# A change to a kernel

A Trainium2 kernel in raw Bass. Each change is traced through the code before it is run; then its result is given, and at the end why.

## The inputs

From the reference program:

~~~python
D_MODEL = 1024
BATCH = 1
SEQ = 256
DEPTH = 2
CHUNK = 64
Q_BLOCK = 128
MEM_LEN = 256
A_HEADS = 8
A_HEAD_DIM = 64
A_LEFT_CHUNKS = 8
A_BAND = (A_LEFT_CHUNKS + 1) * CHUNK
A_REL_MIN = -(CHUNK - 1)
A_REL_MAX = 256
A_REL_SIZE = A_REL_MAX - A_REL_MIN + 1
B_HEADS = 8
B_Q_LORA = 384
B_KV_LORA = 256
B_NOPE = 64
B_ROPE = 32
B_V = 64
ROPE_BASE = 10000.0
C_HEADS = 8
C_HEAD_DIM = 64
N_BRANCHES = 3
BRANCH_WIDTH = 512
A_COLS = 3 * A_HEADS * A_HEAD_DIM
B_COLS = B_Q_LORA + B_KV_LORA + B_ROPE
C_COLS = 3 * C_HEADS * C_HEAD_DIM
GATE_COLS = N_BRANCHES * D_MODEL
IN_COLS = A_COLS + B_COLS + C_COLS + C_HEADS + GATE_COLS
XA_HEADS = 4
XA_HEAD_DIM = 128
FFN_HIDDEN = ((8 * D_MODEL // 3 + 255) // 256) * 256
LN_EPS = 1e-5
RMS_EPS = 1e-6
CTX_LEN = 256
GRID_W = 64
A_WIDTH = 512
A_GROUPS = 4
CHUNK_2 = 128
B_QK_DIM = 64
B_V_DIM = 2 * B_QK_DIM
B_WIDTH = B_HEADS * B_V_DIM
QK_COLS = 2 * B_HEADS * B_QK_DIM
ROPE_THETA = 10000.0
C_WIDTH = 512
CONV_W = 3
N_BRANCH = 3
A_U = 0
def setup_inputs(seed=0):
    out = dict(first_inputs(seed))
    for name, value in second_inputs(seed + 1).items():
        if name != "x":
            out[name + "_2"] = value
    return out
def setup_inputs(seed=0):
    import zlib
    import numpy as np
    out = dict(_drawn_inputs(seed))
    spreads = {}
    factors = {'b_gate': 8.0,
     'b_q_norm': 8.0,
     'b_kv_norm': 8.0,
     'norm1_g_2': 4.497,
     'norm2_g_2': 18.791,
     'sgu_ln_g_2': 49.944,
     'sgu_b_2': 49.648,
     'q_norm_g_2': 29.551,
     'k_norm_g_2': 34.774,
     'lam_q1_2': 3.299,
     'lam_k1_2': 200.0,
     'lam_q2_2': 6.346,
     'lam_k2_2': 200.0,
     'subln_g_2': 200.0,
     'ffn_conv_b_2': 20.447}
    for name, (base, spread) in spreads.items():
        noise = np.random.default_rng([zlib.crc32(name.encode()), seed]).standard_normal(out[name].shape)
        drawn = base * np.exp(spread * noise) if base else spread * noise
        out[name] = __import__('jax').numpy.asarray(drawn.astype(out[name].dtype))
    for name, factor in factors.items():
        out[name] = (out[name] * factor).astype(out[name].dtype)
    return out
~~~

## The kernel

This version passes the check below. Parts that the changes do not touch are left out, as marked.

~~~python
from collections import Counter
from contextlib import ExitStack, contextmanager
import concourse.bass as bass
from concourse import mybir
F32, F32R, I32, BF16 = mybir.dt.float32, mybir.dt.float32r, mybir.dt.int32, mybir.dt.bfloat16
ALU, ACT, AX = mybir.AluOpType, mybir.ActivationFunctionType, mybir.AxisListType
P, D, T, L = 128, 1024, 256, 2
KD = D // P
CH = 512
SLOTS, UNIT = 4, 1024
FFN = 2816
NCH = FFN // 256
# ... lines 13 to 17 left out
QL, KVL, NH = 384, 256, 8
# ... lines 19 to 21 left out
P2 = dict(norm1=0, norm2=8, sgu_g=16, q_g=20, k_g=21, sub_g=22, conv=23, ffn_conv=35, ada_b=211)
NP2 = 259
# ... lines 24 to 38 left out
    def next(self, sem, n=1, view=""):
        self.seen[(sem.name, view)] += n
        return self.value((sem.name, view))
    def ahead(self, sem, n=1, view=""):
        value = self.next(sem, n, view)
        self.seen[(sem.name, view)] -= n
        return value
    def skip(self, sem, n=1, view=""):
        self.seen[(sem.name, view)] += n
    @contextmanager
    def loop(self, count):
        me = (self.name, self.n)
        self.n += 1
        before = Counter(self.seen)
        with self.eng.Fori(0, count) as i:
            self.loops.append((i, self.strides.get(me, {})))
            yield i
            self.loops.pop()
        per = {k: v - before[k] for k, v in self.seen.items() if v != before[k]}
        self.found[me] = per
        for k, v in per.items():
            self.seen[k] = before[k] + v * count
def at(start, n):
    return slice(start, start + n) if isinstance(start, int) else bass.ds(start, n)
def build(nc, a, strides):
    found = {}
    with ExitStack() as ctx:
        def sb(name, words, dt=F32, parts=P):
            return ctx.enter_context(nc.sbuf_tensor(name, [parts, words], dt))
        x = sb("x", KD * T)
        in_hi, in_lo = sb("in_hi", KD * T, F32R), sb("in_lo", KD * T, F32R)
        Z = sb("Z", 72 * T)
        br_hi, br_lo = sb("br_hi", 16 * T, F32R), sb("br_lo", 16 * T, F32R)
        raw = [sb(f"raw{i}", UNIT) for i in range(SLOTS)]
# ... lines 73 to 75 left out
        probs = sb("probs", 4 * CH)
        ytok = sb("ytok", 2 * T)
        c1, c2 = sb("c1", NC1), sb("c2", NC2 + 4)
        cosE, sinE = sb("cosE", T), sb("sinE", T)
        par1_all, par1 = sb("par1_all", L * NP1), sb("par1", NP1)
        par2_all, par2 = sb("par2_all", L * NP2), sb("par2", NP2)
        mods_all, mod = sb("mods_all", L * 48 * 2), sb("mod", 48)
        mscale = sb("mscale", 16)
        silc = sb("silc", 16)
        small = sb("small", 256)
# ... lines 86 to 90 left out
        lin = ctx.enter_context(nc.psum_tensor("lin", [P, 2, 2 * CH], F32))
        aux = ctx.enter_context(nc.psum_tensor("aux", [P, 4, CH], F32))
        def sem(name):
            return ctx.enter_context(nc.semaphore(name))
        raw_free = sem("raw_free")
        hi_ready = sem("hi_ready")
        lo_ready = sem("lo_ready")
        units_used = sem("units_used")
        x_ready = sem("x_ready")
        x_hi = sem("x_hi")
        inputs_ready = sem("inputs_ready")
# ... lines 102 to 109 left out
        proj_ready = sem("proj_ready")
# ... lines 111 to 158 left out
        yb_norm = sem("yb_norm")
        yb_trans = sem("yb_trans")
        yb_hi = sem("yb_hi")
# ... lines 162 to 167 stand in the diff
        c_landed = sem("c_landed")
        pos_landed = sem("pos_landed")
        zconst_landed = sem("zconst_landed")
        rope_ang = sem("rope_ang")
        rope_sin = sem("rope_sin")
        setup_done = sem("setup_done")
        landed = [ctx.enter_context(nc.semaphore(f"landed{i}")) for i in range(SLOTS)]
        lin_free = [ctx.enter_context(nc.semaphore(f"lin_free{i}")) for i in range(2)]
        def zt(i, n=1):
            return Z[:, i * T:(i + n) * T]
# ... lines 178 to 188 left out
        def chunk_units(unit, view, k, kn, kper, c, width=CH):
            for j in range(0, kn, kper):
                unit(view[:, at(k + j, kper), at(c, width)])
# ... lines 192 to 194 left out
        def ffn_units(unit, loop, gu, down, l):
# ... lines 196 to 204 left out
                down_pair(2 * i)
                gate_up(2 * i + 2)
                down_pair(2 * i + 1)
# ... lines 208 to 214 stand in the diff
            chunk_units(unit, w_in1, k, KD, 2, B_COL)
            chunk_units(unit, w_in1, k, KD, 4, B_COL + CH, 160)
            for j in range(3):
                chunk_units(unit, w_in1, k, KD, 2, C_COL + j * CH)
            chunk_units(unit, w_in1, k, KD, 4, F_COL, NH)
            for j in range(4):
# ... lines 221 to 226 stand in the diff
                    chunk_units(unit, w_in1, k, KD, 2, d * CH + (GATE_COL + n * D))
                    chunk_units(unit, wbr, l * 12 + n * 4, 4, 1, d * CH)
            wide_units(unit, kview(a["w_mix_out"]), k, KD)
            for j in range(2):
                chunk_units(unit, kview(a["xa_w_kv"]), k, KD, 2, j * CH)
            chunk_units(unit, kview(a["xa_w_q"]), k, KD, 2, 0)
            wide_units(unit, kview(a["xa_w_o"]), l * 4, 4)
            ffn_units(unit, loop, gu1, kview(a["ffn_w_down"]), l)
        def second_units(unit, loop, l):
# ... lines 236 to 242 left out
            with loop(2) as d:
                for n, (k0, kn, kper) in enumerate(br):
                    chunk_units(unit, w_in2, k, KD, 2, d * CH + (GATE2_COL + n * D))
                    chunk_units(unit, mix, l * 24 + k0, kn, kper, d * CH)
            wide_units(unit, mix, l * 24, KD)
            ffn_units(unit, loop, gu2, kview(a["ffn_down_2"]), l)
# ... lines 249 to 270 stand in the diff
            def load(src):
                slot = n[0] % SLOTS
                n[0] += 1
                dst = raw[slot][:, 0:src.free_size()].rearrange("p (k c) -> p k c", k=src.shape[1])
                sp.dma_start(dst, src).then_inc(landed[slot], 16)
            ada = kview(a["ada_w_2"])
            def load_ada(src):
# ... lines 278 to 303 stand in the diff
                n[0] += 1
# ... lines 305 to 311 stand in the diff
            n = [0]
            ident, ones = c1[:, 0:128], c1[:, 128:256]
            def tile(buf, i, n=1):
                return buf[:, i * T:(i + n) * T]
# ... lines 316 to 321 stand in the diff
                pe.matmul(out, wh, xh, start=start, stop=False, skip_group_check=True)
                pe.matmul(out, wh, xl, start=False, stop=False, skip_group_check=True)
                return pe.matmul(out, wl, xh, start=False, stop=stop, skip_group_check=True)
            def feature_chunk(p, kn, kper, base=0, src=None, width=CH, tiles=((0, P), (P, P), (2 * P, P), (3 * P, P))):
                xh, xl = src or (in_hi, in_lo)
                pe.wait_ge(lin_free[p], t.next(lin_free[p]))
                for k0 in range(0, kn, kper):
# ... lines 329 to 334 left out
                    mm.then_inc(units_used, 1)
# ... lines 336 to 339 left out
            def token_chunk(p, src=None):
                xh, xl = src or (in_hi, in_lo)
                pe.wait_ge(lin_free[p], t.next(lin_free[p]))
# ... lines 343 to 366 left out
            def ffn():
# ... lines 368 to 370 left out
                def down(hp):
                    pe.wait_ge(hid_lo, t.next(hid_lo))
                    for k in range(2):
# ... lines 374 to 378 left out
                        mm.then_inc(units_used, 1)
# ... lines 380 to 386 left out
                for k in range(2):
                    for half in range(2):
# ... lines 389 to 393 left out
                        mm.then_inc(units_used, 1)
            def merge(bases, kns, ready, n):
                with t.loop(2):
                    for br in range(3):
                        feature_chunk(0, KD, 2)
# ... lines 399 to 405 stand in the diff
                        pe.wait_ge(bias_landed, t.ahead(bias_landed, 32))
                        pe.wait_ge(rope_done, t.ahead(rope_done))
                        pe.wait_ge(ftok_read, t.ahead(ftok_read))
                    pe.wait_ge(staged, t.next(staged))
                    for s in range(2):
                        for tt in range(2):
                            out = aux[:, s, tt * T:(tt + 1) * T]
                            mm = pe.matmul(out, q_st[0:rows, s * T + tt * P:s * T + (tt + 1) * P],
                                           k_st[0:rows, s * 2 * T:s * 2 * T + T], start=True, stop=not rel)
                            if rel:
                                mm = pe.matmul(out, c1[:, C1["flip"]:C1["flip"] + P],
# ... lines 417 to 422 stand in the diff
                        pe.wait_ge(exp_done, t.next(exp_done))
                        for tt in range(2):
                            for kt in range(2):
# ... lines 426 to 431 stand in the diff
                    values(pair, 1, vbase, dv)
                    pe.wait_ge(y_tok_ready, t.next(y_tok_ready))
                    w = 2 * dv // P
# ... lines 435 to 448 left out
            def first_layer():
                pe.wait_ge(inputs_ready, t.next(inputs_ready))
# ... lines 451 to 502 left out
                pe.wait_ge(lin_free[0], t.next(lin_free[0]))
                pe.wait_ge(lin_free[1], t.next(lin_free[1]))
# ... lines 505 to 523 left out
                head_pairs(4, 64, 8, 64, True)
                t.skip(bias_landed, 32)
                t.skip(rope_done)
                t.skip(ftok_read)
                head_pairs(4, 96, 34, 64)
                head_pairs(4, 64, 46, 64)
                merge((0, 4, 8), (4, 4, 4), y_lo_done, 1)
                pe.wait_ge(inputs_ready, t.next(inputs_ready))
                wide(KD, (in_hi, in_lo))
                pe.wait_ge(inputs_ready, t.next(inputs_ready))
                feature_chunk(1, KD, 2, 0, (br_hi, br_lo))
                feature_mean(aux[:, 3, 0:T], x, resid_ready, mean_ready)
                token_chunk(0, (br_hi, br_lo))
# ... lines 537 to 543 stand in the diff
                feature_mean(aux[:, 3, T:2 * T], zt(32, 8), sq_ready, var_ready)
                pe.wait_ge(inputs_ready, t.next(inputs_ready))
                ffn()
                feature_mean(lin[:, 0, 0:T], x, resid_ready, mean_ready)
                feature_mean(lin[:, 0, T:2 * T], zt(32, 8), sq_ready, var_ready)
            def qk_norm_tiles(rotate):
                with t.loop(4):
                    pe.wait_ge(qk_sq, t.next(qk_sq))
                    pe.matmul(aux[:, 2, :], c2[:, C2["blk"]:C2["blk"] + P], probs[:, 0:CH],
                              start=True, stop=True).then_inc(qk_ss, 1)
                    if rotate:
                        pe.wait_ge(qk_norm, t.next(qk_norm))
                        pe.matmul(aux[:, 3, :], c2[:, C2["perm"]:C2["perm"] + P], probs[:, CH:2 * CH],
                                  start=True, stop=True).then_inc(qk_swap, 1)
# ... lines 558 to 578 left out
            def second_layer(kts, rotate):
# ... lines 580 to 591 left out
                pe.wait_ge(lin_free[1], t.next(lin_free[1]))
# ... lines 593 to 602 left out
                pe.wait_ge(lin_free[0], t.next(lin_free[0]))
                pe.wait_ge(lin_free[1], t.next(lin_free[1]))
# ... lines 605 to 611 left out
                pe.wait_ge(inputs_ready, t.next(inputs_ready))
                wide(KD, (in_hi, in_lo))
                feature_mean(aux[:, 3, 0:T], zt(0, 8), sq_ready, var_ready)
                pe.wait_ge(inputs_ready, t.next(inputs_ready))
# ... lines 616 to 637 stand in the diff
            feature_chunk(0, KD, 2)
            feature_chunk(1, KD, 2)
# ... lines 640 to 649 stand in the diff
        def _(act):
            t = Count(act, "act", strides, found)
            n = [0]
            def hi_parts(count):
                for _ in range(count):
                    slot = n[0] % SLOTS
                    n[0] += 1
                    act.wait_ge(landed[slot], t.next(landed[slot], 16))
                    act.wait_ge(units_used, t.next(units_used))
                    act.activation(whi[slot][:, :], raw[slot][:, :], ACT.Copy).then_inc(hi_ready, 1)
            def chunk_done(units):
                hi_parts(units)
                act.wait_ge(units_used, t.next(units_used, units, "done"))
# ... lines 663 to 665 left out
            def evacuate(p, units, dst, src=None, func=ACT.Copy):
                chunk_done(units)
                act.activation(dst, lin[:, p, :] if src is None else src, func).then_inc(lin_free[p], 1)
            def input_hi(dst, src):
                act.wait_ge(x_ready, t.next(x_ready))
                act.activation(dst, src, ACT.Copy).then_inc(x_hi, 1)
            def root(dst, src, done, scale, e):
                act.activation(dst, src, ACT.Sqrt, bias=eps[0:dst.shape[0], e:e + 1], scale=scale).then_inc(done, 1)
# ... lines 674 to 680 left out
            def head_pairs(pairs, masked):
                with t.loop(pairs):
                    for s in range(2):
                        act.wait_ge(maxed, t.next(maxed))
                        for tt in range(2):
                            c, o = 2 * s + tt, slice(s * CH + tt * T, s * CH + (tt + 1) * T)
                            act.activation(probs[:, o], probs[:, o] if masked else aux[:, s, tt * T:(tt + 1) * T], ACT.Exp,
                                           bias=small[:, 132 + c:133 + c], accum_out=small[:, 136 + c:137 + c])
                        act.drain().then_inc(exp_done, 1)
                    for s in range(2):
                        act.wait_ge(trans_done, t.next(trans_done))
                        act.activation(probs[:, (2 + s) * CH:(3 + s) * CH], aux[:, 2, :], ACT.Copy).then_inc(pt_ready, 1)
            def gates(bias):
                with t.loop(2):
                    if bias:
                        act.wait_ge(gate_bias, t.next(gate_bias))
                    for br in range(3):
                        chunk_done(4)
                        if bias:
                            for j in range(4):
                                i = act.activation(zt(4 * br + j), lin[:, 0, j * T:(j + 1) * T], ACT.Sigmoid,
                                                   bias=gbias[:, 4 * br + j:4 * br + j + 1])
# ... lines 703 to 724 left out
            def first_layer(l):
                for tt in range(2):
                    src = a["rel"][at(l * NH, NH), :]
                    win = bass.AP(src.tensor, src.offset + (129 - tt * P), [[1, P], [2 * T, NH], [1, T]])
                    act.dma_start(zt(50 + tt * NH, NH).rearrange("p (h t) -> p h t", h=NH), win).then_inc(bias_landed, 16)
# ... lines 730 to 746 left out
                act.activation(small[:, 64:80], small[:, 48:64], ACT.Exp, scale=-1.0)
                act.drain()
                act.activation(small[:, 80:96], small[:, 64:80], ACT.Ln, bias=eps[:, 2:3]).then_inc(f_log, 1)
                for half in range(2):
# ... lines 751 to 757 stand in the diff
                                   ACT.Copy).then_inc(lin_free[0], 1)
# ... lines 759 to 764 stand in the diff
                act.wait_ge(mem_landed, t.next(mem_landed, 16))
                act.activation(br_hi[:, 0:8 * T], zt(20, 8), ACT.Copy).then_inc(x_hi, 1)
# ... lines 767 to 772 left out
                act.drain().then_inc(proj_ready, 1)
# ... lines 774 to 788 left out
            def qk_norm_tiles(first):
                with t.loop(4) as i:
                    act.activation(probs[:, 0:CH], zdyn(i * 2 + first, 2), ACT.Square).then_inc(qk_sq, 1)
                    act.wait_ge(qk_ss, t.next(qk_ss))
                    root(q_st[:, :], aux[:, 2, :], qk_std, 1.0 / 64, 1)
                    act.wait_ge(qk_done, t.next(qk_done))
# ... lines 795 to 797 left out
            def diff_heads(kts):
                with t.loop(4):
                    for s in range(2):
                        for tt in range(2):
                            act.wait_ge(maxed, t.next(maxed))
                            for m in range(2):
                                act.activation(probs[:, m * CH:m * CH + kts * P], aux[:, m, 0:kts * P], ACT.Exp,
                                               bias=small[:, 132 + m:133 + m], accum_out=small[:, 136 + m:137 + m])
# ... lines 806 to 809 left out
            def second_layer(l, kts, rotate):
# ... lines 811 to 825 left out
                act.drain().then_inc(proj_ready, 1)
# ... lines 827 to 836 left out
                act.activation(small[:, 176:192], small[:, 160:176], ACT.Sqrt, scale=2.0 ** -16).then_inc(yb_std, 1)
                act.wait_ge(yb_trans, t.next(yb_trans))
                act.activation(br_hi[:, 4 * T:12 * T], lin[:, :, :].rearrange("p a b -> p (a b)"), ACT.Copy,
                               scale=small[:, 20:21]).then_inc(yb_hi, 1)
# ... lines 841 to 847 left out
                act.wait_ge(resid2, t.next(resid2))
            for p in range(2):
# ... lines 850 to 861 stand in the diff
            evacuate(1, 4, zt(20, 4))
            evacuate(0, 4, zt(24, 4))
            evacuate(1, 4, zt(28, 4))
# ... lines 865 to 879 stand in the diff
        def _(dve):
            t = Count(dve, "dve", strides, found)
            settle = dve.drain
            def copy(dst, src):
                return dve.tensor_scalar(dst, src, 1.0, None, ALU.mult)
            def tt_(dst, a0, b0, op):
                return dve.tensor_tensor(dst, a0, b0, op)
            def skip(units):
                t.skip(units_used, units)
            def chunk_done(units):
                dve.wait_ge(units_used, t.next(units_used, units))
            def input_lo(dst, src, hi):
                dve.wait_ge(x_hi, t.next(x_hi))
                tt_(dst, src, hi.bitcast(F32), ALU.subtract).then_inc(inputs_ready, 1)
            def split(dst, src):
                hi, lo = dst
                settle().then_inc(x_ready, 1)
                input_lo(lo, src, hi)
            def pair(hi, lo, i, k):
                return hi[:, i * T:(i + k) * T], lo[:, i * T:(i + k) * T]
            linear_in = pair(in_hi, in_lo, 0, KD)
            def residual(units, src):
                chunk_done(units)
                for p in range(2):
                    xs = x[:, p * 4 * T:(p + 1) * 4 * T]
                    if src is None:
                        dve.scalar_tensor_tensor(xs, xs, ALPHA, lin[:, p, :], ALU.mult, ALU.add).then_inc(lin_free[p], 1)
# ... lines 907 to 909 left out
            def layer_norm(g, b, mean):
                dve.wait_ge(mean_ready, t.next(mean_ready))
                tt_(three(x[:, :], KD), three(x[:, :], KD), over(mean, KD), ALU.subtract).then_inc(centred, 1)
# ... lines 913 to 917 left out
                for k in range(KD):
                    xs = x[:, k * T:(k + 1) * T]
                    dve.tensor_scalar(xs, xs, par1[:, g + k:g + k + 1], par1[:, b + k:b + k + 1], ALU.mult, ALU.add)
# ... lines 921 to 927 stand in the diff
                    last.then_inc(staged, 1)
                    for s in range(2):
                        dve.wait_ge(scores_done, t.next(scores_done))
                        scores, src = probs[:, s * CH:(s + 1) * CH], aux[:, s, :]
                        if mask:
                            mask(i, s, scores, src)
                            settle()
                            src = scores
                        dve.tensor_reduce(small[:, 128 + 2 * s:130 + 2 * s], three(src, 2), AX.X, ALU.max)
                        settle()
                        dve.tensor_scalar(small[:, 132 + 2 * s:134 + 2 * s], small[:, 128 + 2 * s:130 + 2 * s], -1.0, None,
                                          ALU.mult).then_inc(maxed, 1)
                    dve.wait_ge(exp_done, t.next(exp_done, 2))
                    dve.reciprocal(small[:, 140:144], small[:, 136:140])
                    settle()
                    dve.wait_ge(pv_done, t.next(pv_done, 2))
                    for s in range(2):
                        last = tt_(three(ytok[:, :], 2)[:, :, s * dv:(s + 1) * dv],
                                   three(aux[:, 3, s * 2 * dv:(s + 1) * 2 * dv], 2),
                                   small[:, 140 + 2 * s:142 + 2 * s].unsqueeze(2).to_broadcast([P, 2, dv]), ALU.mult)
                    last.then_inc(y_tok_ready, 1)
                    dve.wait_ge(y_trans_done, t.next(y_trans_done))
                    w = 2 * dv // P
                    hi, lo = (b[:, at(i * (w * T) + y * T, w * T)] for b in (br_hi, br_lo))
# ... lines 952 to 957 stand in the diff
                    return stage_half(kd, i + k, s, 1.0)
                return stage
            def stage_latent(i, s, qd, kd):
                dve.tensor_scalar(qd[0:96, :], zdyn(i * 2 + (18 + s), 1, 0, 96), 96 ** -0.5, None, ALU.mult)
                return copy(kd[0:96, :], zdyn(i * 2 + (26 + s), 1, 0, 96))
            def stage_memory(i, s, qd, kd):
                dve.wait_ge(proj_ready, t.ahead(proj_ready))
# ... lines 965 to 967 left out
            def mask_chunks(i, s, dst, src):
                tt_(dst, src, chunk_mask, ALU.add)
            def mask_forget(i, s, dst, src):
                bias = three(zt(50, 16), 2)[:, :, at(i * (2 * T) + s * T, T)]
                tt_(three(dst, 2), three(src, 2), bias, ALU.subtract)
            def merge(acc, tmp):
                with t.loop(2) as d:
                    if acc == 40:
                        copy(gbias[:, :], par1[:, at(d * 12 + P1["b_gate"], 12)]).then_inc(gate_bias, 1)
                    out = zdyn(d * 4 + acc, 4)
                    for br in range(3):
                        dve.wait_ge(gates_ready, t.next(gates_ready))
                        chunk_done(8)
                        tt_(out if br == 0 else zt(tmp, 4), lin[:, 1, :], zt(4 * br, 4), ALU.mult).then_inc(lin_free[1], 1)
# ... lines 982 to 986 left out
            def ffn(conv):
                def hidden(p, units, j):
                    if conv:
# ... lines 990 to 1003 left out
                        for c in range(4):
                            last = dve.scalar_tensor_tensor(o[c][:, 0:T - 1], u[c][:, 1:T], w[c][:, 2:3], o[c][:, 0:T - 1],
# ... lines 1006 to 1027 left out
            def first_layer(l):
# ... lines 1029 to 1045 left out
                tt_(av, v, nv, ALU.max).then_inc(f_abs, 1)
# ... lines 1047 to 1049 left out
                tt_(lf, small[:, 208:224], ln, ALU.subtract).then_inc(logf_ready, 1)
                dve.wait_ge(f_bc, t.next(f_bc))
                copy(small[:, 112:128], aux[:, 3, 0:16]).then_inc(ftok_read, 1)
                dve.wait_ge(rope_swap, t.next(rope_swap))
                dve.wait_ge(proj_ready, t.next(proj_ready))
# ... lines 1055 to 1058 left out
                tt_(kr, probs[64:96, 0:T], probs[64:96, T:2 * T], ALU.add).then_inc(rope_done, 1)
                settle()
                dve.tensor_scalar(three(Z[64:96, 26 * T:34 * T], NH), over(kr, NH, 32), 1.0, None, ALU.mult)
                with t.loop(4) as i:
                    q = zdyn(i * 2 + 18, 2, 0, 96)
                    tt_(three(probs[0:96, CH:2 * CH], 2), three(q, 2), over(cosE[0:96, :], 2, 96), ALU.mult)
                    dve.wait_ge(rope_swap, t.next(rope_swap))
                    tt_(three(probs[0:96, 0:CH], 2), three(aux[0:96, 2, :], 2), over(sinE[0:96, :], 2, 96), ALU.mult)
# ... lines 1067 to 1083 stand in the diff
                residual(8, None)
                layer_norm(P1["ln_mix_g"], P1["ln_mix_b"], aux[:, 3, 0:T])
                head_pairs(2, stage_memory, P, None, 0)
                t.skip(proj_ready)
# ... lines 1088 to 1092 left out
            def layer_params(l, stream):
                copy(par2[:, :], par2_all[:, at(l * NP2, NP2)])
                copy(mod[:, :], mods_all[:, :].rearrange("p (t s) -> p t s", s=2)[:, at(l * 48, 48), stream])
                settle()
                for i, (sc, g) in enumerate(((8, P2["norm1"]), (32, P2["norm2"]))):
                    dve.scalar_tensor_tensor(mscale[:, 8 * i:8 * i + 8], mod[:, sc:sc + 8], 1.0, par2[:, g:g + 8],
                                             ALU.add, ALU.mult)
                settle()
            def rms_modulate(i, shift):
                dve.wait_ge(std_ready, t.next(std_ready))
                dve.reciprocal(q_st[:, 0:T], q_st[:, 0:T])
                settle()
                tt_(three(zt(8, 8), KD), three(x[:, :], KD), over(q_st[:, 0:T], KD), ALU.mult)
                settle()
                for k in range(KD):
                    dve.tensor_scalar(zt(8 + k), zt(8 + k), mscale[:, 8 * i + k:8 * i + k + 1], mod[:, shift + k:shift + k + 1],
                                      ALU.mult, ALU.add)
                split(linear_in, zt(8, 8))
# ... lines 1111 to 1119 left out
            def qk_norm_tiles(first, gain, rotate):
                g = par2[:, gain:gain + 1]
                cos, sin = c2[:, C2["cos"]:C2["cos"] + T], c2[:, C2["sin"]:C2["sin"] + T]
                with t.loop(4) as i:
                    z = zdyn(i * 2 + first, 2)
                    dve.wait_ge(qk_std, t.next(qk_std))
                    dve.reciprocal(q_st[:, :], q_st[:, :])
                    settle()
                    if not rotate:
                        dve.scalar_tensor_tensor(z, z, g, q_st[:, :], ALU.mult, ALU.mult)
                    else:
                        qn, sw = probs[:, CH:2 * CH], probs[:, 2 * CH:3 * CH]
                        dve.scalar_tensor_tensor(qn, z, g, q_st[:, :], ALU.mult, ALU.mult).then_inc(qk_norm, 1)
                        settle()
                        dve.wait_ge(qk_swap, t.next(qk_swap))
                        tt_(three(sw, 2), three(aux[:, 3, :], 2), over(sin, 2), ALU.mult)
                        tt_(three(qn, 2), three(qn, 2), over(cos, 2), ALU.mult)
                        settle()
                        tt_(z, qn, sw, ALU.add)
                    settle().then_inc(qk_done, 1)
            def diff_heads(kts):
                ratio = small[:, 144:146]
                with t.loop(4) as i:
                    if kts == 4:
                        dve.wait_ge(kv_landed, t.ahead(kv_landed, 16))
                    for s in range(2):
                        for m in range(2):
                            stage_half(q_st[:, m * T:(m + 1) * T], i + (8 + 4 * m), s, 64 ** -0.5)
                            last = stage_half(k_st[:, m * CH:m * CH + T], i + (16 + 4 * m), s, 1.0)
                            if kts == 4:
                                last = stage_half(k_st[:, m * CH + T:(m + 1) * CH], i + (44 + 4 * m), s, 1.0)
# ... lines 1151 to 1169 left out
            def second_layer(l, stream, kts, rotate):
# ... lines 1171 to 1209 left out
                for tt in range(2):
                    vt = zt(4 + 2 * tt, 2)
                    last = dve.tensor_scalar(vt, vt, small[:, 40 + 2 * tt:41 + 2 * tt], small[:, 14 + tt:15 + tt],
# ... lines 1213 to 1216 left out
                for g in range(4):
                    last = dve.scalar_tensor_tensor(three(zt(4 + g), 2), three(lin[:, 1, g * T:(g + 1) * T], 2),
# ... lines 1219 to 1226 left out
                qk_norm_tiles(16, P2["k_g"], rotate)
# ... lines 1228 to 1248 left out
                tt_(y, y, r.unsqueeze(2).to_broadcast([P, 16, P]), ALU.mult).then_inc(yb_norm, 1)
                dve.wait_ge(yb_hi, t.next(yb_hi))
                for p in range(2):
                    o = slice((4 + 4 * p) * T, (8 + 4 * p) * T)
                    dve.scalar_tensor_tensor(br_lo[:, o], lin[:, p, :], small[:, 20:21], br_hi[:, o].bitcast(F32),
                                             ALU.mult, ALU.subtract).then_inc(lin_free[p], 1)
                settle().then_inc(inputs_ready, 1)
# ... lines 1256 to 1266 left out
            dve.sem_inc(y_lo_done, 1)
            t.skip(units_used, SLOTS)
            t.skip(raw_free, SLOTS)
# ... lines 1270 to 1289 stand in the diff
            settle()
            dve.tensor_scalar(ang, ang, c1[0:96, C1["invf"]:C1["invf"] + 1], None, ALU.mult)
# ... lines 1292 to 1295 left out
            def wrapped(src, quarter, table):
# ... lines 1297 to 1309 left out
                dve.tensor_scalar(r, r, -3.1415925, None, ALU.max).then_inc(rope_ang, 1)
                dve.wait_ge(rope_sin, t.next(rope_sin))
# ... lines 1312 to 1322 stand in the diff
    return found
def tiles(v):
    return v.reshape(v.shape[:-1] + (-1, P)).swapaxes(-1, -2)
def shape_constants():
    import numpy as np
    i = np.arange(P)
    c1 = np.zeros((P, NC1), np.float32)
# ... lines 1330 to 1338 left out
    c1[64:96, C1["invf"]] = np.tile(invf, 2)
# ... lines 1340 to 1357 left out
def kernel(**inputs):
# ... lines 1359 to 1364 left out
    c1, cz, c2 = shape_constants()
# ... lines 1366 to 1372 left out
    par2 = np.concatenate([tiles(v["norm1_g_2"]), tiles(v["norm2_g_2"]), tiles(v["sgu_ln_g_2"])] + twice
                          + [tiles(v["subln_g_2"]), conv, taps, tiles(v["ada_b_2"])], -1)
    rel = np.zeros((L * NH, 2 * T), np.float32)
    rel[:, :v["a_rel_bias"].shape[-1]] = v["a_rel_bias"].reshape(L * NH, -1)[:, ::-1]
    data = dict(
        x_t=feature_major(v["x"]), ctx_t=feature_major(v["ctx_2"]), mem_t=feature_major(v["mem"]),
        positions=v["positions"], const1=c1, const_z=cz, const2=c2,
        par1=par1.transpose(1, 0, 2).reshape(P, L * NP1), par2=par2.transpose(1, 0, 2).reshape(P, L * NP2),
        c_pair=np.stack([tiles(v["c_2"][0]), tiles(v["c_ctx_2"])], -1).reshape(P, 2 * KD),
# ... lines 1382 to 1391 left out
    def program(strides):
        nc = bacc.Bacc("TRN2", target_bir_lowering=False, num_devices=1)
# ... lines 1394 to 1399 stand in the diff
    nc, _ = program(strides)
    r = run(nc, [{f"in_{n}": np.ascontiguousarray(w) for n, w in data.items()}], core_ids=[0])
    out = np.asarray(r.results[0]["out_x"])
    return out.reshape(P, KD, T).transpose(2, 1, 0).reshape(1, T, D)
~~~

## The check

Each version is built for the chip and then run in the instruction-level simulator with its race detector on. The run must end, and the outputs must be finite and agree with the reference within bounds. A version can fail by a data race, a semaphore race, a deadlock, NaN or inf, wrong values, a read of memory that it has not written, or a refusal by the build. The simulator fills memory that was never written with NaN and refuses most reads of bytes that still belong to an earlier tile.

## Change 1, to the kernel above

~~~diff
--- before.py
+++ after.py
@@ -162,6 +162,8 @@
         out_ready = sem("out_ready")
         out_sent = sem("out_sent")
         x_landed = sem("x_landed")
+        x_done = sem("x_done")
+        x_stored = sem("x_stored")
         const_landed = sem("const_landed")
         par_landed = sem("par_landed")
         bf_landed = sem("bf_landed")
@@ -208,7 +210,7 @@
             for k in range(2):
                 for half in range(2):
                     unit(down[:, at(l * (2 * NCH) + 2 * (NCH - 1) + k, 1), half * CH:(half + 1) * CH])
-        def first_units(unit, loop, l):
+        def first_units(unit, loop, l, modulation):
             k = l * KD
             for j in range(3):
                 chunk_units(unit, w_in1, k, KD, 2, A_COL + j * CH)
@@ -221,6 +223,7 @@
                 unit(kview(a["b_w_uq"])[:, at(l * 3, 3), j * 192:(j + 1) * 192])
             for j in range(4):
                 unit(kview(a["b_w_ukv"])[:, at(l * 2, 2), j * 256:(j + 1) * 256])
+            modulation(l)
             wbr = kview(a["w_branch"])
             with loop(2) as d:
                 for n in range(3):
@@ -249,22 +252,22 @@
         def context_kv_units(unit, l):
             for j in range(4):
                 chunk_units(unit, w_in2, l * KD, KD, 2, QK_COL + 2 * CH + j * CH)
-        def all_units(unit, loop):
+        def all_units(unit, loop, modulation):
+            with loop(L) as l:
+                first_units(unit, loop, l, modulation)
             second_units(unit, loop, 0)
             context_kv_units(unit, 1)
-            with loop(L) as l:
-                first_units(unit, loop, l)
             with loop(L) as l:
                 second_units(unit, loop, l)
             for _ in range(SLOTS):
                 unit(w_in2[:, 0:2, 0:CH])
-        ADA_UNITS = L * 12 * 4
+        ADA_UNITS = 3 * 4 * 4
         @block.sync
         def _(sp):
             t = Count(sp, "sp", strides, found)
-            for dst, src, sem in ((silc[:, :], a["c_pair"], c_landed), (par2_all[:, :], a["par2"], par_landed),
+            for dst, src, sem in ((x[:, :], a["x_t"], x_landed), (silc[:, :], a["c_pair"], c_landed), (par2_all[:, :], a["par2"], par_landed),
                                   (par1_all[:, :], a["par1"], par_landed), (c2[:, :], a["const2"], const_landed),
-                                  (c1[:, :], a["const1"], const_landed), (x[:, :], a["ctx_t"], x_landed)):
+                                  (c1[:, :], a["const1"], const_landed)):
                 sp.dma_start(dst, src).then_inc(sem, 16)
             sp.dma_start(bforget[:, :], a["b_forget"].unsqueeze(0).to_broadcast([P, L * NH])).then_inc(bf_landed, 16)
             n = [0]
@@ -278,26 +281,32 @@
                 sp.wait_ge(raw_free, t.next(raw_free))
                 sp.wait_ge(raw_free, 1)
                 load(src)
-            for l in range(L):
-                with t.loop(12) as j:
-                    chunk_units(load_ada, ada, l * KD, KD, 2, j * CH)
-            first = [SLOTS]
+            after_modulation = [0]
+            def load_modulation(l):
+                sp.wait_ge(lo_ready, t.next(lo_ready, SLOTS))
+                sp.wait_ge(lo_ready, 1)
+                for part in range(3):
+                    with t.loop(4) as j:
+                        chunk_units(load_ada, ada, l * KD, KD, 2, j * CH + part * 4 * CH)
+                after_modulation[0] = SLOTS
             def load_weight(src):
-                if first[0]:
-                    first[0] -= 1
-                    sp.wait_ge(raw_free, t.next(raw_free))
+                if after_modulation[0]:
+                    k = SLOTS + 1 - after_modulation[0]
+                    after_modulation[0] -= 1
+                    sp.wait_ge(raw_free, t.ahead(raw_free, k))
+                    sp.wait_ge(raw_free, 1)
                 else:
                     sp.wait_ge(lo_ready, t.next(lo_ready))
                     sp.wait_ge(lo_ready, 1)
                 load(src)
-            all_units(load_weight, t.loop)
+            all_units(load_weight, t.loop, load_modulation)
             sp.wait_ge(out_ready, t.next(out_ready))
             sp.dma_start(a["out"], x[:, :]).then_inc(out_sent, 16)
             sp.wait_ge(out_sent, t.next(out_sent, 16))
         @block.gpsimd
         def _(pool):
             t = Count(pool, "pool", strides, found)
-            pool.wait_ge(raw_free, SLOTS + ADA_UNITS)
+            pool.sem_inc(lo_ready, SLOTS)
             n = [0]
             def lo_part(src):
                 slot = n[0] % SLOTS
@@ -305,7 +314,7 @@
                 pool.wait_ge(hi_ready, t.next(hi_ready))
                 pool.tensor_tensor(wlo[slot][:, :], raw[slot][:, :], whi[slot][:, :].bitcast(F32),
                                    ALU.subtract).then_inc(lo_ready, 1)
-            all_units(lo_part, t.loop)
+            all_units(lo_part, t.loop, lambda l: None)
         @block.tensor
         def _(pe):
             t = Count(pe, "pe", strides, found)
@@ -316,6 +325,7 @@
             def next_unit():
                 slot = n[0] % SLOTS
                 n[0] += 1
+                t.skip(landed[slot], 16)
                 pe.wait_ge(lo_ready, t.next(lo_ready))
                 return whi[slot], wlo[slot]
             def product(out, wh, wl, xh, xl, start, stop):
@@ -399,7 +409,20 @@
                         if br == 0:
                             pe.wait_ge(ready, t.ahead(ready, n))
                         feature_chunk(1, kns[br], kns[br] // 4, bases[br], (br_hi, br_lo))
-            def head_pairs(pairs, rows, vbase, dv, rel=False):
+            def modulation(units):
+                if units[0] == 0:
+                    pe.wait_ge(lin_free[0], t.next(lin_free[0]))
+                for u in units:
+                    slot = n[0] % SLOTS
+                    n[0] += 1
+                    pe.wait_ge(landed[slot], t.next(landed[slot], 16))
+                    for k in (2 * u, 2 * u + 1):
+                        for j in range(4):
+                            c = (k - 2 * u) * CH + j * P
+                            mm = pe.matmul(lin[:, 0, 2 * j:2 * j + 2], raw[slot][:, c:c + P], silc[:, 2 * k:2 * k + 2],
+                                           start=(k == 0 and j == 0), stop=(k == KD - 1), skip_group_check=True)
+                    mm.then_inc(raw_free, 1)
+            def head_pairs(pairs, rows, vbase, dv, rel=False, mod=True):
                 with t.loop(pairs) as pair:
                     pe.wait_ge(y_lo_done, t.next(y_lo_done))
                     if rel:
@@ -417,6 +440,8 @@
                                                Z[:, at(pair * (2 * T) + (50 * T + tt * NH * T + s * T), T)],
                                                start=False, stop=True)
                         mm.then_inc(scores_done, 1)
+                    if mod:
+                        modulation((0, 1))
                     for s in range(2):
                         if s == 1:
                             pe.wait_ge(pt_ready, t.next(pt_ready))
@@ -426,6 +451,8 @@
                                 mm = pe.transpose(aux[:, 2, kt * T + tt * P:kt * T + (tt + 1) * P],
                                                   probs[:, s * CH + tt * T + kt * P:s * CH + tt * T + (kt + 1) * P], ident)
                         mm.then_inc(trans_done, 1)
+                        if mod and s == 0:
+                            modulation((2, 3))
                         if s == 1:
                             values(pair, 0, vbase, dv)
                     pe.wait_ge(pt_ready, t.next(pt_ready))
@@ -537,7 +564,7 @@
                 feature_mean(aux[:, 3, T:2 * T], zt(32, 8), sq_ready, var_ready)
                 pe.wait_ge(inputs_ready, t.next(inputs_ready))
                 feature_chunk(1, KD, 2)
-                head_pairs(2, P, 28, P)
+                head_pairs(2, P, 28, P, mod=False)
                 pe.wait_ge(y_lo_done, t.ahead(y_lo_done))
                 wide(4, (br_hi, br_lo))
                 feature_mean(aux[:, 3, 0:T], x, resid_ready, mean_ready)
@@ -616,22 +643,14 @@
                 ffn()
             pe.sem_inc(raw_free, SLOTS)
             pe.sem_inc(units_used, SLOTS)
+            t.skip(lo_ready, SLOTS)
             pe.wait_ge(setup_done, t.next(setup_done))
             pe.wait_ge(const_landed, t.next(const_landed, 32))
             pe.wait_ge(silu_c, t.next(silu_c))
-            for l in range(L):
-                with t.loop(12):
-                    pe.wait_ge(lin_free[0], t.next(lin_free[0]))
-                    for k0 in range(0, KD, 2):
-                        slot = n[0] % SLOTS
-                        n[0] += 1
-                        pe.wait_ge(landed[slot], t.next(landed[slot], 16))
-                        for k in range(k0, k0 + 2):
-                            for j in range(4):
-                                c = (k - k0) * CH + j * P
-                                mm = pe.matmul(lin[:, 0, 2 * j:2 * j + 2], raw[slot][:, c:c + P], silc[:, 2 * k:2 * k + 2],
-                                               start=(k == 0 and j == 0), stop=(k == KD - 1), skip_group_check=True)
-                        mm.then_inc(raw_free, 1)
+            pe.wait_ge(zconst_landed, t.next(zconst_landed, 16))
+            with t.loop(L):
+                first_layer()
+            t.skip(inputs_ready)
             second_layer(2, False)
             feature_mean(aux[:, 3, 0:T], zt(0, 8), sq_ready, var_ready)
             pe.wait_ge(inputs_ready, t.next(inputs_ready))
@@ -640,10 +659,6 @@
             token_chunk(0)
             token_chunk(1)
             qk_norm_tiles(False)
-            pe.wait_ge(zconst_landed, t.next(zconst_landed, 16))
-            with t.loop(L):
-                first_layer()
-            t.skip(inputs_ready)
             with t.loop(L):
                 second_layer(4, True)
         @block.scalar
@@ -751,7 +766,7 @@
                     p = 1 - half
                     evacuate(p, 2, Z[0:96, (18 + 4 * half) * T:(22 + 4 * half) * T], lin[0:96, p, :])
                 for half in range(2):
-                    chunk_done(2)
+                    act.wait_ge(units_used, t.next(units_used, 2, "done"))
                     act.activation(Z[0:64, (26 + 4 * half) * T:(30 + 4 * half) * T], lin[0:64, 1, :],
                                    ACT.Copy).then_inc(lin_free[1], 1)
                     act.activation(three2(zt(34, 4))[:, :, half * T:(half + 1) * T], three2(lin[:, 0, :])[:, :, 0:T],
@@ -759,6 +774,9 @@
                 act.drain().then_inc(proj_ready, 1)
                 for _ in range(3):
                     head_pairs(4, True)
+                for sl in range(SLOTS):
+                    t.skip(landed[sl], 16 * ADA_UNITS // SLOTS)
+                hi_parts(SLOTS)
                 act.dma_start(zt(20, 8), a["mem_t"]).then_inc(mem_landed, 16)
                 gates(True)
                 input_hi(in_hi[:, :], zt(40, 8))
@@ -850,12 +868,22 @@
                 act.sem_inc(lin_free[p], 1)
             act.wait_ge(c_landed, t.next(c_landed, 16))
             act.activation(silc[:, :], silc[:, :], ACT.Silu).then_inc(silu_c, 1)
-            for sl in range(SLOTS):
-                t.skip(landed[sl], 16 * ADA_UNITS // SLOTS)
             t.skip(units_used, SLOTS, "done")
+            act.dma_start(zt(66, 4), a["const_z"]).then_inc(zconst_landed, 16)
+            act.dma_start(ytok[0:96, 0:T].bitcast(I32), a["positions"].to_broadcast([96, T])).then_inc(pos_landed, 16)
             act.wait_ge(setup_done, t.next(setup_done))
+            input_hi(in_hi[:, :], x[:, :])
             hi_parts(SLOTS)
-            act.wait_ge(x_landed, t.next(x_landed, 16))
+            for table in (sinE, cosE):
+                act.wait_ge(rope_ang, t.next(rope_ang))
+                act.activation(table[0:96, :], probs[0:96, 0:T], ACT.Sin).then_inc(rope_sin, 1)
+            with t.loop(L) as l:
+                first_layer(l)
+            act.wait_ge(x_done, t.next(x_done))
+            act.dma_start(a["x_store"], x[:, :]).then_inc(x_stored, 16)
+            act.wait_ge(x_stored, t.next(x_stored, 16))
+            act.dma_start(x[:, :], a["ctx_t"]).then_inc(x_landed, 16)
+            act.wait_ge(x_landed, t.next(x_landed, 32))
             second_layer(0, 2, False)
             rms_squares()
             evacuate(0, 4, zt(16, 4))
@@ -865,15 +893,8 @@
             act.drain().then_inc(proj_ready, 1)
             qk_norm_tiles(16)
             store_kv(1)
-            act.dma_start(x[:, :], a["x_t"]).then_inc(x_landed, 16)
-            act.dma_start(zt(66, 4), a["const_z"]).then_inc(zconst_landed, 16)
-            act.dma_start(ytok[0:96, 0:T].bitcast(I32), a["positions"].to_broadcast([96, T])).then_inc(pos_landed, 16)
-            for _ in range(2):
-                act.wait_ge(rope_ang, t.next(rope_ang))
-                act.activation(sinE[0:96, :] if _ == 0 else cosE[0:96, :], probs[0:96, 0:T], ACT.Sin).then_inc(rope_sin, 1)
-            input_hi(in_hi[:, :], x[:, :])
-            with t.loop(L) as l:
-                first_layer(l)
+            act.dma_start(x[:, :], a["x_store"]).then_inc(x_landed, 16)
+            act.wait_ge(x_landed, t.next(x_landed, 16))
             with t.loop(L) as l:
                 second_layer(l, 4, True)
         @block.vector
@@ -921,7 +942,7 @@
                 split(linear_in, x[:, :])
             def stage_half(dst, tile, s, scale):
                 return dve.tensor_scalar(dst[0:64, :], zdyn(tile, 1, 64 * s, 64 * s + 64), scale, None, ALU.mult)
-            def head_pairs(pairs, stage, dv, mask, y):
+            def head_pairs(pairs, stage, dv, mask, y, mods=None):
                 with t.loop(pairs) as i:
                     for s in range(2):
                         last = stage(i, s, q_st[:, s * T:(s + 1) * T], k_st[:, s * 2 * T:s * 2 * T + T])
@@ -952,6 +973,13 @@
                     copy(hi, aux[:, 0, 0:w * T])
                     settle()
                     tt_(lo, aux[:, 0, 0:w * T], hi.bitcast(F32), ALU.subtract).then_inc(y_lo_done, 1)
+                    if mods:
+                        l, part = mods
+                        dve.wait_ge(raw_free, t.next(raw_free, 4))
+                        bias = par2_all[:, at(i * 4 + (l * NP2 + (P2["ada_b"] + part * 16)), 4)]
+                        tt_(mods_all[:, at(i * 8 + (l * 96 + part * 32), 8)].rearrange("p (t s) -> p t s", s=2),
+                            lin[:, 0, 0:8].rearrange("p (t s) -> p t s", s=2),
+                            bias.unsqueeze(2).to_broadcast([P, 4, 2]), ALU.add).then_inc(lin_free[0], 1)
             def stage_paired(q, k):
                 def stage(i, s, qd, kd):
                     stage_half(qd, i + q, s, 64 ** -0.5)
@@ -1067,17 +1095,18 @@
                     settle()
                     tt_(q, probs[0:96, 0:CH], probs[0:96, CH:2 * CH], ALU.add).then_inc(rope_done, 1)
                     settle()
-                head_pairs(4, stage_paired(0, 4), 64, mask_chunks, 0)
-                head_pairs(4, stage_latent, 64, mask_chunks, 4)
+                copy(zt(12, 4), lin[:, 0, :]).then_inc(lin_free[0], 1)
+                copy(zt(16, 2), lin[:, 1, 0:2 * T])
+                copy(zt(70, 2), lin[:, 1, 2 * T:4 * T]).then_inc(lin_free[1], 1)
+                head_pairs(4, stage_paired(0, 4), 64, mask_chunks, 0, (l, 0))
+                head_pairs(4, stage_latent, 64, mask_chunks, 4, (l, 1))
                 for tt in range(2):
                     for h in range(NH):
-                        fk = lin[:, h // 4, (h % 4) * T:(h % 4 + 1) * T]
-                        last = dve.scalar_tensor_tensor(zt(50 + tt * NH + h), fk, small[:, 112 + tt * NH + h:113 + tt * NH + h],
+                        fk = zt(12 + h if h < 6 else 64 + h)
+                        dve.scalar_tensor_tensor(zt(50 + tt * NH + h), fk, small[:, 112 + tt * NH + h:113 + tt * NH + h],
                                                         zt(68 + tt), ALU.subtract, ALU.subtract)
-                        if tt == 1 and h % 4 == 3:
-                            last.then_inc(lin_free[h // 4], 1)
-                settle()
-                head_pairs(4, stage_paired(38, 42), 64, mask_forget, 8)
+                settle()
+                head_pairs(4, stage_paired(38, 42), 64, mask_forget, 8, (l, 2))
                 skip(40)
                 merge(40, 36)
                 input_lo(br_lo[:, 0:8 * T], zt(20, 8), br_hi[:, 0:8 * T])
@@ -1270,20 +1299,8 @@
             dve.wait_ge(par_landed, t.next(par_landed, 32))
             dve.wait_ge(bf_landed, t.next(bf_landed, 16))
             dve.wait_ge(const_landed, t.next(const_landed, 32))
-            for l in range(L):
-                with t.loop(12) as j:
-                    dve.wait_ge(raw_free, t.next(raw_free, 4))
-                    b = par2_all[:, at(j * 4 + (l * NP2 + P2["ada_b"]), 4)].unsqueeze(2).to_broadcast([P, 4, 2])
-                    tt_(mods_all[:, at(j * 8 + l * 96, 8)].rearrange("p (t s) -> p t s", s=2),
-                        lin[:, 0, 0:8].rearrange("p (t s) -> p t s", s=2), b, ALU.add).then_inc(lin_free[0], 1)
-            settle()
             dve.wait_ge(x_landed, t.next(x_landed, 16))
-            second_layer(0, 1, 2, False)
-            layer_params(1, 1)
-            rms_modulate(0, 0)
-            skip(16)
-            dve.wait_ge(proj_ready, t.next(proj_ready))
-            qk_norm_tiles(16, P2["k_g"], False)
+            split(linear_in, x[:, :])
             dve.wait_ge(pos_landed, t.next(pos_landed, 16))
             ang, turns, r = probs[0:96, T:2 * T], probs[0:96, 2 * T:3 * T], probs[0:96, 0:T]
             dve.tensor_copy(ang, ytok[0:96, 0:T].bitcast(I32))
@@ -1312,11 +1329,18 @@
             wrapped(ang, 0.0, sinE)
             dve.tensor_scalar(sinE[0:96, :], sinE[0:96, :], c1[0:96, C1["sign"]:C1["sign"] + 1], None, ALU.mult)
             wrapped(ang, 0.25, cosE)
-            dve.wait_ge(x_landed, t.next(x_landed, 16))
             dve.wait_ge(zconst_landed, t.next(zconst_landed, 16))
-            split(linear_in, x[:, :])
             with t.loop(L) as l:
                 first_layer(l)
+            settle().then_inc(x_done, 1)
+            dve.wait_ge(x_landed, t.next(x_landed, 16))
+            second_layer(0, 1, 2, False)
+            layer_params(1, 1)
+            rms_modulate(0, 0)
+            skip(16)
+            dve.wait_ge(proj_ready, t.next(proj_ready))
+            qk_norm_tiles(16, P2["k_g"], False)
+            dve.wait_ge(x_landed, t.next(x_landed, 16))
             with t.loop(L) as l:
                 second_layer(l, 0, 4, True)
             settle().then_inc(out_ready, 1)
@@ -1394,6 +1418,7 @@
         args = {n: nc.dram_tensor(f"in_{n}", w.shape, mybir.dt.from_np(w.dtype), kind="ExternalInput").ap()
                 for n, w in data.items()}
         args["out"] = nc.dram_tensor("out_x", (P, KD * T), F32, kind="ExternalOutput").ap()
+        args["x_store"] = nc.dram_tensor("x_store", (P, KD * T), F32, kind="Internal").ap()
         args["kv_store"] = nc.dram_tensor("kv_store", (L * P, 16 * T), F32, kind="Internal").ap()
         return nc, build(nc, args, strides)
     strides = program({})[1]
~~~

### Trace

1. Hunks in order.
- Semaphores `x_done` and `x_stored` are added.
- `first_units` takes `modulation` and calls it after the `b_w_ukv` units, just before `with loop(2) as d`.
- `all_units` runs the first layers before the context layer. `ADA_UNITS` becomes 48, per layer.
- SP loads `x_t` first. `load_modulation` and `after_modulation` replace `first`, touching `raw[slot]`, `landed[slot]`, `raw_free` and `lo_ready`.
- Pool opens with `sem_inc(lo_ready, SLOTS)`.
- PE: `t.skip(landed)` in `next_unit`; `modulation` writes `lin[:, 0, 0:8]` inside `head_pairs`; setup is reordered.
- ACT: two `chunk_done(2)` lose their `hi_parts`, and `hi_parts(SLOTS)` moves after the head pairs. x is stored, reloaded with ctx and restored.
- DVE: forget sums are copied to tiles 12..17, 70 and 71. Modulation results go to `mods_all`. The order changes.
- DRAM `x_store` is added.

2. x path. `x_landed` receives 16 (SP), 16 (ctx) and 16 (restore). DVE waits 16, 32, 48. ACT waits `next(x_landed, 32)` = 32, then 48. The ctx load follows `x_stored` >= 16, the store follows `x_done`, and DVE reads only after 32. The restore reads `x_store` after `x_stored` was waited for. Whether DVE finishes with x before the restore rests on `store_kv` and ACT's wait chain, partly left out; ACT waits `qk_done` before that. This order holds as far as printed.

3. Forget copies. `fk = zt(12 + h if h < 6 else 64 + h)`: h=0 gives 12, h=3 gives 15, h=5 gives 17, h=6 gives 70, h=7 gives 71. The copies put bank group 0 in 12..15, the first half of group 1 in 16..17, and its second half in 70..71. Z has 72 tiles, so 71 is inside. Is lin written before the copy? The PE lines 505 to 523 are left out. DVE has waited for `f_bc` and five `rope_swap`s, and PE completes matmuls in program order, but their position relative to the sums is unseen. No fault is printed.

4. `lin_free[0]`. DVE adds one increment from the copy (replacing the old one) and 12 from the pairs. PE adds 12 waits, one at each `units[0] == 0`. The first modulation waits for the copy's increment, and the merge's chunk takes the last. The counts agree. The accumulation starts only at k=0, j=0, so the other seven matmuls at k=0 or 1 meet cleared or own bits in the bank. Aux matmuls in between lie in other banks.

5. Modulation indices. Columns `j * CH + part * 4 * CH` reach (3 + 8) * 512 = 5632, the last of 12 chunks. Destination for l=1, part=2, i=3: 24 + 96 + 64 = 184, eight wide, ending at 192 = L*96. Bias offset: 12 + 32 = 44, four wide, ends at 48. All inside.

6. Slots. Units ahead of `modulation(l)`: 12 + 4 + 2 + 12 + 2 + 4 + 4 = 40, a multiple of four, so the modulation begins at slot 0. Each j-trip loads 4 and each layer 48, so the next weight is again at slot 0. ACT skips 16*12 per landed semaphore, matching PE's 12 waits per slot.

7. SP entering modulation, layer 0. Before it SP has `lo_ready` seen = 40. `t.next(lo_ready, SLOTS)` waits 44, which is the initial 4 plus 40 subtractions, so every raw slot is read out. Modulation unit m waits `raw_free` >= m+1. Unit 4 waits 5: PE's initial 4 plus unit 0's use. After 48 units seen = 48. The entry is sound.

8. SP leaving modulation. The counter `after_modulation[0] = SLOTS` is Python state, spent when code is emitted. Where are the four units emitted? The next call after `modulation(l)` is in

`with loop(2) as d:` / `for n in range(3):` / `chunk_units(unit, w_in1, k, KD, 2, ...)`.

That gate chunk has KD/2 = 4 units, so the whole special branch is emitted inside a loop body which the machine runs twice. For SP, `loop` is `t.loop`, a real `Fori`.

9. Trip d=0. The body has 3 * (4 + 4) = 24 units; number them 40..63. Units 40..43 wait `raw_free` 49..52, correct for the modulation's last users. Then unit 44 waits `lo_ready` 45, meaning unit 40 subtracted: correct. The middle unit 52 waits 53. The last, 63, waits 64, meaning units up to 59 are subtracted. Only 20 `next` calls occur, so `loop` finds 20 per trip.

10. Trip d=1. Units 64..67 run the same emitted instructions: `raw_free` >= 49..52, whose inner stride is zero because `ahead` leaves `seen` unchanged. These are already true. Unit 64 goes to `raw[0]`, holding unit 60. Reuse needs `lo_ready` >= 65, while SP has only seen 64. Units 65..67 need 66..68 and get nothing. Does another wait cover it? `sp.wait_ge(raw_free, 1)` is constant, and the branch has no `lo_ready` wait.

11. The lag continues. Unit 68 waits `lo_ready` 65 where 69 is needed, and each later unit is four short. In unit 68's case unit 60 has been subtracted, but not necessarily unit 64, which it overwrites. The prefetch is thus two units deep on one raw slot.

12. What collides? ACT reads `raw[0]` in `hi_parts` and Pool reads it in `lo_part` for unit 60, while SP's DMA for unit 64 writes the same bytes, unordered with either. SP has also not learned that DMA 60 landed, and the Trainium skill's page on DMA says two DMAs are ordered only by the completion semaphore. The two DMAs share `landed[0]` as well, so ACT's wait for unit 60 can mix increments. The mixed semaphore is a second form of the same fault. If it runs on, weights would be wrong.

13. Could timing hide it? ACT converts a unit only after `units_used` advances, so unit 60 waits for PE to finish unit 56, while SP issues 64 right behind 63. Pool has done 59 then and may still be due 60. No chain orders them on any schedule, and a detector working on order sees it.

14. Weighing. The indices, `lin_free` counts and x swap close. The certain fault is the four `raw_free` waits compiled into a two-trip loop: at d=1 of the first layer's merge, the DMA into `raw[0]` is unordered with reads of its previous contents. The same reuse disturbs `landed`, but the overwritten memory is the direct conflict. The forecast is a data race on a raw slot, a semaphore race being the next likeliest label.

Verdict before the run: it fails with a data race (chance of passing: 5 in 100).

### Result

The version failed with a data race.

~~~text
RaceCondition: Single-core race (core 0)
WRITE(raw0) without proper synchronization with prior op READ(raw0) which is Pool instruction #66, but this WRITE is only synchronized with Pool instructions through #65. The current op is SDMA packets on HWDGE queue of SP (qSPDynamicHW) engines 0,1,2,3,4,5,6,7,8,9,10,11,12,13,14,15 (#119 on engine 0).
Prior Instruction I-3403 :  PL TensorTensor wait:S[hi_ready]>=R[Pool_tmp_3400] out=[dt.float32r@wlo0_set:[[1024, 128], [1, 1024]]] in=[dt.float32@raw0_set:[[1024, 128], [1, 1024]], dt.float32@whi0_set:[[1024, 128], [1, 1024]]] op=AluOpType.subtract  update:S[lo_ready]++1
Current Instruction I-660 :  SP DMACopy out=[dt.float32@raw0_set:[[1024, 128], [512, 2], [1, 512]], R64[SP_bcreg0_lo:SP_bcreg0_hi]] in=[dt.float32@in_w_in_set:R[SP_tmp_658][[6824, 128], [873472, 2], [1, 512]], R64[SP_bcreg0_lo:SP_bcreg0_hi]] queue=qSPDynamicHW mode=Copy oob_is_err=True cce_op=AluOpType.bypass single_packet=False ant_dge_precooked=True  update:S[landed0]+=16
~~~

## Trying a fix

Step 10 found it: the SP write (I-660, #119 on engine 0) is unit 64 entering raw0; the Pool read #66 is unit 60, and #65 is unit 59. The repair needs one wait before the loop and ordinary `lo_ready` counts within it.

~~~diff
--- before.py
+++ after.py
@@ -282,21 +282,15 @@
                 sp.wait_ge(raw_free, 1)
                 load(src)
-            after_modulation = [0]
             def load_modulation(l):
-                sp.wait_ge(lo_ready, t.next(lo_ready, SLOTS))
+                sp.wait_ge(lo_ready, t.ahead(lo_ready, SLOTS))
                 sp.wait_ge(lo_ready, 1)
                 for part in range(3):
                     with t.loop(4) as j:
                         chunk_units(load_ada, ada, l * KD, KD, 2, j * CH + part * 4 * CH)
-                after_modulation[0] = SLOTS
+                sp.wait_ge(raw_free, t.ahead(raw_free, SLOTS))
+                sp.wait_ge(raw_free, 1)
             def load_weight(src):
-                if after_modulation[0]:
-                    k = SLOTS + 1 - after_modulation[0]
-                    after_modulation[0] -= 1
-                    sp.wait_ge(raw_free, t.ahead(raw_free, k))
-                    sp.wait_ge(raw_free, 1)
-                else:
-                    sp.wait_ge(lo_ready, t.next(lo_ready))
-                    sp.wait_ge(lo_ready, 1)
+                sp.wait_ge(lo_ready, t.next(lo_ready))
+                sp.wait_ge(lo_ready, 1)
                 load(src)
             all_units(load_weight, t.loop, load_modulation)
~~~

Entry still waits `lo_ready` 44 but leaves SP's count at 40. Exit waits `raw_free` 52, four initial plus 48 uses, so every modulation read has ended. Units 40 to 43 wait 41 to 44, unit 44 waits 45, and unit 64 waits 65 on the second trip. PE needs no weight before its modulation ends, so no cycle appears. The reordered context layer was not reached and may hide another fault; a pass is likelier. Chance of passing: 77 in 100.

The patched version passed the check.

The pass confirms that unit 64 lacked an ordering after unit 60's last read; it says nothing of a chip, where the patched version was not run. The patch cures this with the ordinary count and keeps the modulation inside the head pairs. It orders slightly more than the reuse needs: in the first layer, units 40 to 42 now wait for `raw_free` 52 instead of 49 to 51. "PE needs no weight" is too wide: it uses units 0 to 39 first, all issued before modulation.

## Why change 1 failed

The rule, from the message and the code, is that a slot's overwrite must be ordered after its last read. Which wait a Python counter chooses is fixed when the code is emitted, and the choice then holds for every trip of a hardware loop. Before the change `first` was spent once, on the first four weight units after the modulation loads. The call of `second_units` that emitted them stood outside any loop, but the first lines of that function are left out.

A chip is exposed too. Engines synchronize only through semaphores, so the DMA may replace bytes still unread.

The trace in hindsight. Steps 8 to 10 decided it, and they hold: the special branch is compiled into a loop of two trips and serves only the first. Step 11's "each later unit is four short" holds, for the units that wait for `lo_ready`, only until the second layer's second merge trip, which drops four more counts; from there on such units are eight short. The last sentence of step 12 is too strong: the weights could be wrong, but an unordered write may also land after the read.

Step 12's second form, two loads sharing `landed[0]`, was not reported. In the patched version it is gone, since unit 64 is issued only after unit 60 has been subtracted.

Step 3 rested on left-out PE lines and step 2 partly on `store_kv`. The failing run stopped in the first layer's merge, before the x swap. The patched version passed with both places unchanged, which settles them for the simulator only.

To carry over. When Python state chooses a ring's refill wait, check whether the units it serves are emitted inside a hardware loop, and recount the slot's last reader on the later trips.
